# A change to a kernel

A Trainium2 kernel in raw Bass. Each change is traced through the code before it is run; then its result is given, and at the end why.

## The inputs

From the reference program:

~~~python
D_MODEL = 1024
BATCH = 1
SEQ = 256
DEPTH = 2
CHUNK = 64
D_MIX = 1024
RWKV_HEADS = 6
RWKV_HEAD_DIM = 64
RWKV_WIDTH = 384
DECAY_LORA = 64
ICLR_LORA = 64
GATE_LORA = 128
RWKV_IN = 1408
RWKV_GN_EPS = 64e-5
S5_GROUPS = 16
S5_GROUP_CH = 16
S5_WIDTH = 256
S5_STATE = 64
S5_MIN_STEP = 1e-3
S5_MAX_STEP = 1e-1
ATTN_HEADS = 6
ATTN_HEAD_DIM = 64
ATTN_WIDTH = 384
LEFT_CHUNKS = 8
BAND_CHUNKS = 9
BAND = 576
MAX_REL = 128
N_IN = 2816
D_FF = 2816
N_EXPERTS = 8
TOP_K = 2
N_DENSE_LAYERS = (DEPTH + 1) // 2
N_MOE_LAYERS = DEPTH // 2
RMS_EPS = 1e-6
kernel_name = 'hybrid_chunk_streaming_block'
~~~

The reference program's inputs, by name, type and shape:

~~~text
x: float32 [1, 256, 1024]
norm_mix_pre: float32 [2, 1024]
norm_mix_post: float32 [2, 1024]
norm_ffn_pre: float32 [2, 1024]
norm_ffn_post: float32 [2, 1024]
w_in: float32 [2, 1024, 2816]
w_out: float32 [2, 1024, 1024]
rwkv_mu: float32 [2, 1408]
rwkv_w0: float32 [2, 384]
rwkv_w_up: float32 [2, 64, 384]
rwkv_a0: float32 [2, 384]
rwkv_a_up: float32 [2, 64, 384]
rwkv_g_up: float32 [2, 128, 384]
rwkv_k_k: float32 [2, 384]
rwkv_k_a: float32 [2, 384]
rwkv_r_k: float32 [2, 6, 64]
rwkv_ln_w: float32 [2, 384]
rwkv_ln_b: float32 [2, 384]
s5_a_re: float32 [2, 16, 64]
s5_a_im: float32 [2, 16, 64]
s5_log_step: float32 [2, 16]
s5_b_re: float32 [2, 16, 64, 16]
s5_b_im: float32 [2, 16, 64, 16]
s5_c_re: float32 [2, 16, 16, 64]
s5_c_im: float32 [2, 16, 16, 64]
s5_d: float32 [2, 16, 16]
s5_w_glu: float32 [2, 256, 256]
s5_b_glu: float32 [2, 256]
s5_norm: float32 [2, 256]
attn_rel_bias: float32 [2, 6, 257]
attn_norm: float32 [2, 384]
ffn_w_gate: float32 [1, 1024, 2816]
ffn_w_up: float32 [1, 1024, 2816]
ffn_w_down: float32 [1, 2816, 1024]
moe_router: float32 [1, 1024, 8]
moe_w_gate: float32 [1, 8, 1024, 2816]
moe_w_up: float32 [1, 8, 1024, 2816]
moe_w_down: float32 [1, 8, 2816, 1024]
~~~

## The kernel

This version passes the check below. Parts that the changes do not touch are left out, as marked.

~~~python
from contextlib import ExitStack
import numpy as np
import concourse.bass as bass
from concourse import mybir
F32 = mybir.dt.float32
F32R = mybir.dt.float32r
ALU = mybir.AluOpType
ACT = mybir.ActivationFunctionType
AX = mybir.AxisListType
P = 128
D = 1024
S = 256
NT = S // P
KD = D // P
LAYERS = 2
EXPERTS = 8
MORE = 3
COLUMNS = EXPERTS + MORE + 1
F = 2816
FC = 256
CHUNKS = F // FC
WIN = 2816
WT = WIN // P
UNIT = 2048
UNITS = 7
USES = []
for _i in range(CHUNKS + 2):
    USES += [(_i, 0), (_i, 1)] if _i < CHUNKS else []
    USES += [(_i - 2, 2)] if _i >= 2 else []
NUSES = len(USES)
SPLIT_PLACE = [0, 1, 2, 3] * 3 + [0, 1, 2] * 3 + [0, 1, 2, 3] * 3
AHEAD = 3
assert NUSES == len(SPLIT_PLACE) == 33
EPS = 1e-6
GN_EPS = 64e-5
NEG_HALF_EXP = -0.6065306597126334
TWO_PI = 6.283185307179586
TWO_PI_HI = 6.28125
TWO_PI_LO = TWO_PI - TWO_PI_HI
ROUND = 12582912.0
GELU_C = 0.7978845608028654
COLS = {}
_at = 0
for _name, _n in [("mix_pre", 8), ("ffn_pre", 8), ("mu", 11), ("w0", 3), ("a0", 3), ("k_k", 3), ("k_a", 3),
                  ("r_k", 3), ("ln_w", 3), ("ln_b", 3), ("s5_d", 2), ("b_glu", 2), ("s5_norm", 2),
                  ("attn_norm", 3), ("a_re", 8), ("a_im", 8), ("log_step", 8)]:
    COLS[_name] = (_at, _n)
    _at += _n
NCOL = _at
LEVELS = 7
CONST = {}
_at = 0
for _name, _n in [("ident", 128), ("ones", 128), ("ones_head", 128), ("masks", 256), ("level", LEVELS * 128),
                  ("scan", 256), ("iota", 128)]:
    CONST[_name] = (_at, _n)
    _at += _n
NCONST = _at
def constants():
    i = np.arange(P)
    s, t = i[:, None], i[None, :]
    strict, incl = (s < t), (s <= t)
    level = [((s // (2 * m)) == (t // (2 * m))) & (s % (2 * m) < m) & (t % (2 * m) >= m)
             for m in (1 << np.arange(LEVELS))]
    scan = np.ones((P, S))
    scan[:, ::P] = 0
    parts = [np.eye(P), np.ones((P, P)), (s // 64) == (t // 64), strict, incl, *level, scan,
             np.broadcast_to(i, (P, P))]
    return np.concatenate([np.asarray(a, np.float32) for a in parts], axis=1)
ARENA = {}
def _place(start, items):
    at = start
    for name, n in items:
        ARENA[name] = (at, n)
        at += n
    return at
RING_END = UNITS * UNIT
_end = _place(RING_END, [
    ("x", NT * D), ("hT", KD * S), ("hn", NT * D), ("const", NCONST), ("cols", NCOL), ("b_blk", 512),
    ("c_blk", 512), ("w_glu", 512), ("lora", 384), ("g_up", 384), ("E", 4096), ("act", 1152),
    ("small", 320), ("router", 64)])
SCRATCH = _end
_end = _place(SCRATCH, [("kh", 768), ("bh", 768), ("pT", 11 * 257 + 1), ("pm", 2816), ("a", 768), ("lw", 768),
                        ("c", 768), ("qkT", 1536), ("vA", 768), ("bias", 2304), ("s", 1536),
                        ("PT", 1536), ("aO", 768)])
MIX_END = SCRATCH + 18432
assert _end <= MIX_END
ARENA_END = _place(MIX_END, [("natural", 2304), ("bonus", 768), ("g", 768)])
# ... lines 88 to 102 left out
SMALL = {}
# ... lines 104 to 112 left out
    def __init__(self):
        self.at = {}
        self.per = {}
        self.final = False
class Engine:
    def __init__(self, name, sems, steps):
        self.name, self.sems, self.steps = name, sems, steps
        self.count, self.part, self.i, self.start = 0, "before", None, 0
    def step(self, name=None):
        self.count += 1
        if name is not None:
            self.steps.at[name] = (self.name, self.count, self.part)
        return self.sems[self.name], 1
    def enter(self, i):
        self.part, self.i, self.start = "loop", i, self.count
    def leave(self, total):
        self.steps.per[self.name] = self.count - self.start
        self.part, self.i, self.count = "after", total, self.start
    def value(self, engine, value, part, back=0):
        if part != "before":
            value = value + self.steps.per.get(engine, 1) * (self.i - back)
        return self.sems[engine], value
    def last(self):
        part = self.part
        if part != "before" and self.count == self.start:
            part = "loop"
        return self.value(self.name, self.count, part)
    def at(self, name, back=0):
        if name not in self.steps.at and self.steps.final:
            raise KeyError(name)
        engine, value, part = self.steps.at.get(name, ("pe", 1 << 12, "before"))
        return self.value(engine, value, part, back)
def build(nc, steps, io):
    ctx = ExitStack()
    with ctx:
        arena = ctx.enter_context(nc.sbuf_tensor("arena", [P, SCRATCH], F32))
        with nc.sbuf_tensor("scratch", [P, ARENA_END - SCRATCH], F32) as scratch:
            pass
        split = ctx.enter_context(nc.sbuf_tensor("split", [P, 4, 2, UNIT], F32R))
        hTr = ctx.enter_context(nc.sbuf_tensor("hTr", [P, 2, KD, S], F32R))
        actTr = ctx.enter_context(nc.sbuf_tensor("actTr", [P, 2, 2, 2, P], F32R))
        ps = ctx.enter_context(nc.psum_tensor("ps", [P, 8, 512], F32))
        sems = {n: ctx.enter_context(nc.semaphore(f"{n}_done")) for n in ("pe", "act", "dve", "pool")}
        unit_filled = [ctx.enter_context(nc.semaphore(f"unit_filled{i}")) for i in range(UNITS)]
        x_loaded = ctx.enter_context(nc.semaphore("x_loaded"))
        const_loaded = ctx.enter_context(nc.semaphore("const_loaded"))
        params_loaded = ctx.enter_context(nc.semaphore("params_loaded"))
        bias_loaded = ctx.enter_context(nc.semaphore("bias_loaded"))
        gain_loaded = ctx.enter_context(nc.semaphore("gain_loaded"))
        router_loaded = ctx.enter_context(nc.semaphore("router_loaded"))
        out_stored = ctx.enter_context(nc.semaphore("out_stored"))
        def V(name, *dims):
            at, n = ARENA[name]
            size = int(np.prod(dims)) if dims else n
            a = arena[:, at:at + size] if at < SCRATCH else scratch[:, at - SCRATCH:at - SCRATCH + size]
            if len(dims) > 1:
                names = "abcd"[:len(dims)]
                a = a.rearrange(f"p ({' '.join(names)}) -> p {' '.join(names)}", **dict(zip(names, dims)))
            return a
        def C(name):
            at, n = CONST[name]
            return V("const")[:, at:at + n]
        def col(name, i=None):
            at, n = COLS[name]
            c = V("cols")
            return c[:, at:at + n] if i is None else c[:, at + i:at + i + 1]
        def sm(name, i=None, n=1):
            at, k = SMALL[name]
            s = V("small")
            return s[:, at:at + k] if i is None else s[:, at + i:at + i + n]
        def unit(i):
            return arena[:, i * UNIT:(i + 1) * UNIT]
        x, hT, hn = V("x", NT, D), V("hT", KD, S), V("hn", NT, D)
        ident, ones, ones_head = C("ident"), C("ones"), C("ones_head")
        E = V("E", 2, 8, S)
        pT, pm = V("pT", 11, 257), V("pm", 11, S)
        AR = V("AR", 3, NT, 2, P)
        kh, bh = V("kh", 3, S), V("bh", 3, S)
        natural = V("natural", 3, NT, 384)
        MAT = V("MAT", 12, 4, P)
        T, TT, Pm, Am = (V(n, 2, 6, P) for n in ("T", "TT", "Pm", "Am"))
        act_buf = V("act")[:, 0:1024].rearrange("p (a b) -> p a b", a=4)
        uT, qkT, vA = V("uT", 2, S), V("qkT", 6, S), V("vA", NT, 384)
        def bc(a, n):
            return a.unsqueeze(2).to_broadcast([P, a.shape[1], n])
        ffn_sum, hTe, y_sb = V("ffn_sum", NT, D), V("hTe", KD, P), V("y")
        disp, gated, gatedT = V("disp", NT, P), V("gated", NT, P), V("gatedT", NT, P)
        slot_of, gate_of = V("slot_of", NT, COLUMNS), V("gate_of", NT, COLUMNS)
        passes_at = ARENA["small"][0] + SMALL["passes"][0]
        passes = arena[0:1, passes_at:passes_at + 17].bitcast(mybir.dt.int32)
        block = ctx.enter_context(nc.Block())
        statics = []
        for L in range(LAYERS):
            statics += [("win", L, g) for g in range(WT // 2)] + [("wout", L, g) for g in range(KD // 2)]
            if L == 0:
                statics += [("ffn", 0, k) for k in range(NUSES)]
        assert len(statics) % UNITS == 0
        number = {u: k for k, u in enumerate(statics)}
        def place(kind, L, g):
            return number[(kind, L, g)] % UNITS
        def filled(kind, L, g):
            k = number[(kind, L, g)]
            return unit_filled[k % UNITS], 16 * (k // UNITS + 1)
        def filled_of_pass(k, i):
            per_pass = len(range(k % UNITS, NUSES, UNITS))
            return unit_filled[k % UNITS], 16 * (len(statics) // UNITS + k // UNITS + 1) + i * (16 * per_pass)
        def before(k, places):
            same = [q for q in range(NUSES) if places[q] == places[k]]
            earlier = [q for q in same if q < k]
            return (earlier[-1], 0) if earlier else (same[-1], 1)
        turn_before = {USES.index((max(j - 1, 0), 2)) if j else USES.index((2, 0)): j for j in range(CHUNKS)}
        LAST_GATE_UP = USES.index((CHUNKS - 1, 1))
        TURN_GATED, GATHER = 2, 8
        GATED_TURNED = USES.index((TURN_GATED + 1, 0))
        def split_last(k):
            return SPLIT_PLACE[(k + AHEAD) % NUSES] == SPLIT_PLACE[k]
        ring_place = [k % UNITS for k in range(NUSES)]
        @block.sync
        def _(sp):
            en = Engine("sp", sems, steps)
            sp.dma_start(V("x", NT, D), io["x"].rearrange("(n p) d -> p n d", p=P)).then_inc(x_loaded, 16)
            sp.dma_start(V("const"), io["const"]).then_inc(const_loaded, 16)
            def params(L):
                for k, name in enumerate(["cols", "b_blk", "c_blk", "w_glu", "lora", "g_up"]):
                    sp.dma_start(V(name), io[name][L]).then_inc(params_loaded, 16)
            params(0)
            sp.dma_start(V("router"), io["router"]).then_inc(router_loaded, 16)
            for k, (kind, L, g) in enumerate(statics):
                if (kind, L, g) == ("win", 1, 0):
                    sp.wait_ge(*en.at("0 ffn hT low 7"))
                    sp.wait_ge(*en.at("0 mix used params"))
                    params(1)
                if (kind, L, g) == ("ffn", 0, UNITS):
                    sp.wait_ge(*en.at("0 mix post gained"))
                    sp.dma_start(V("ffn_gain"), io["ffn_post"][0:1].to_broadcast([P, D])).then_inc(gain_loaded, 16)
                if k >= UNITS:
                    sp.wait_ge(*en.at("%s %d %d read" % statics[k - UNITS]))
                source = {"win": io["w_in"][L], "wout": io["w_out"][L], "ffn": io["ffn"]}[kind]
                sp.dma_start(unit(k % UNITS), source[g]).then_inc(unit_filled[k % UNITS], 16)
                if (kind, g) == ("wout", KD // 2 - 1):
                    sp.wait_ge(*en.at(f"{L} s5 scratch free"))
                    sp.dma_start(V("bias"), io["bias"][L]).then_inc(bias_loaded, 16)
                    sp.dma_start(V("mix_gain"), io["mix_post"][L:L + 1].to_broadcast([P, D])).then_inc(gain_loaded, 16)
            for k in range(UNITS):
                sp.wait_ge(*en.at("%s %d %d read" % statics[len(statics) - UNITS + k]))
                sp.dma_start(unit(k), io["moe"][k]).then_inc(unit_filled[k], 16)
            sp.wait_ge(*en.at("logits psum"))
            sp.dma_start(V("ffn_gain"), io["ffn_post"][1:2].to_broadcast([P, D])).then_inc(gain_loaded, 16)
            sp.wait_ge(*en.at("passes"))
            sp.wait_ge(*en.at(f"first split {AHEAD - 1}"))
            total = sp.value_load(passes[:, 16:17], min_val=EXPERTS, max_val=EXPERTS + MORE)
            def rest(expert):
                for k in range(UNITS, NUSES):
                    sp.wait_ge(*en.at(f"moe split {k - UNITS}", back=2 if k - UNITS < AHEAD else 1))
                    sp.dma_start(unit(k % UNITS), io["moe"][expert * NUSES + k]).then_inc(unit_filled[k % UNITS], 16)
            with sp.Fori(1, total) as i:
                en.enter(i)
                rest(sp.value_load(passes[:, bass.ds(i - 1, 1)], min_val=0, max_val=EXPERTS - 1))
                expert = sp.value_load(passes[:, bass.ds(i, 1)], min_val=0, max_val=EXPERTS - 1)
                for k in range(UNITS):
                    sp.wait_ge(*en.at(f"moe split {before(k, ring_place)[0]}", back=1))
                    sp.dma_start(unit(k), io["moe"][expert * NUSES + k]).then_inc(unit_filled[k], 16)
            en.leave(total)
            rest(sp.value_load(passes[:, bass.ds(total - 1, 1)], min_val=0, max_val=EXPERTS - 1))
            for k in range(AHEAD):
                sp.wait_ge(*en.at(f"moe split {before(k, ring_place)[0]}", back=1))
                sp.dma_start(unit(k)[:, 0:16], io["moe"][k][:, 0:16]).then_inc(unit_filled[k], 16)
            sp.wait_ge(*en.at("final"))
            sp.dma_start(io["out"].rearrange("(n p) d -> p n d", p=P), x).then_inc(out_stored, 16)
            sp.wait_ge(out_stored, 16)
        @block.tensor
        def _(t):
            pe = Engine("pe", sems, steps)
            def mm(out, lhsT, rhs, start=True, stop=True, **kw):
                return nc.tensor.matmul(out, lhsT, rhs, start=start, stop=stop, **kw)
            reader = {}
            def take(banks, by):
                for b in banks:
                    for r in reader.get(b, ()):
                        t.wait_ge(*pe.at(r))
                    reader[b] = (by,) if isinstance(by, str) else tuple(by)
            def hidden(L, which):
                for c in range(KD):
                    take([c], f"{L} {which} hT low {c}" if (L, which) == (0, "ffn") else f"{L} {which} hT {c}")
                    for n in range(NT):
                        t.wait_ge(*pe.at(f"{L} {which} hn {n}"))
                        last = nc.tensor.transpose(ps[:, c, n * P:(n + 1) * P], hn[:, n, c * P:(c + 1) * P], ident)
                    last.then_inc(*pe.step(f"{L} {which} hT psum {c}"))
            def ffn(tag, tiles, after=lambda i: None):
                parts, loop = CHUNKS * tiles, pe.part == "loop"
                k = 0
                def same(p):
                    return (p - 2, 0) if p >= 2 else (parts - 1 - (parts - 1 - p) % 2, 1)
                for i in range(CHUNKS + 2):
                    for half in range(2 if i < CHUNKS else 0):
                        t.wait_ge(*pe.at(f"{tag} split {k}", back=1 if loop and k < AHEAD else 0))
                        w = split[:, SPLIT_PLACE[k], :, :].rearrange("p a (c m) -> p a c m", c=4)
                        for n in range(tiles):
                            p = i * tiles + n
                            if half == 0 and (p >= 2 or loop):
                                q, back = same(p)
                                t.wait_ge(*pe.at(f"{tag} act {q}", back=back))
                            for c in range(4):
                                for a, b in ((0, 0), (0, 1), (1, 0)):
                                    last = mm(ps[:, p % 2, :], hTr[:, a, 4 * half + c, n * P:(n + 1) * P], w[:, b, c, :],
                                              start=(half == 0 and c == 0 and (a, b) == (0, 0)),
                                              stop=(half == 1 and c == 3 and (a, b) == (1, 0)), skip_group_check=True)
                            last.then_inc(*pe.step(f"{tag} gate_up {p}" if half else None))
                        steps.at[f"{tag} used {k}"] = ("pe", pe.count, pe.part)
                        k += 1
                    after(i)
                    for n in range(tiles if 1 <= i <= CHUNKS else 0):
                        p = (i - 1) * tiles + n
                        t.wait_ge(*pe.at(f"{tag} act {p}"))
                        if p >= 2 or loop:
                            q, back = same(p)
                            t.wait_ge(*pe.at(f"{tag} actT {q}", back=back))
                        for m in range(2):
                            last = nc.tensor.transpose(ps[:, 2 + p % 2, m * P:(m + 1) * P],
                                                       act_buf[:, p % 2, m * P:(m + 1) * P], ident)
                        last.then_inc(*pe.step(f"{tag} turned {p}"))
                    if i < 2:
                        continue
                    t.wait_ge(*pe.at(f"{tag} split {k}"))
                    w = split[:, SPLIT_PLACE[k], :, :].rearrange("p a (m d) -> p a m d", m=2)
                    if loop and i == 2:
                        t.wait_ge(*pe.at("moe summed 1"))
                    for n in range(tiles):
                        p = (i - 2) * tiles + n
                        t.wait_ge(*pe.at(f"{tag} actT {p}"))
                        for m in range(2):
                            for a, b in ((0, 0), (0, 1), (1, 0)):
                                for h in range(2):
                                    last = mm(ps[:, 4 + 2 * n + h, :], actTr[:, p % 2, a, m, :],
                                              w[:, b, m, h * 512:(h + 1) * 512],
                                              start=(i == 2 and m == 0 and (a, b) == (0, 0)),
                                              stop=(i == CHUNKS + 1 and m == 1 and (a, b) == (1, 0)),
                                              skip_group_check=True)
                        last.then_inc(*pe.step(f"{tag} down {p}"))
                    steps.at[f"{tag} used {k}"] = ("pe", pe.count, pe.part)
                    k += 1
            def gather(tag):
                for b in range(2):
                    for c in range(4 * b, 4 * b + 4):
                        for n in range(NT):
                            last = mm(ps[:, 6 + b, (c % 4) * P:(c % 4 + 1) * P], hn[:, n, c * P:(c + 1) * P],
                                      disp[:, n, :], start=(n == 0), stop=(n == NT - 1))
                    last.then_inc(*pe.step(f"{tag} gathered {b}"))
            def scatter(tag):
                t.wait_ge(*pe.at("moe y taken", back=1))
                t.wait_ge(*pe.at("moe hTe 1", back=1))
                for q in range(4):
                    n, h = q // 2, q % 2
                    mm(ps[:, 4 + q, :], gatedT[:, n, :], y_sb[:, h * 512:(h + 1) * 512]
                       ).then_inc(*pe.step(f"{tag} scattered {q}"))
            def experts():
                t.wait_ge(*pe.at("disp built"))
                gather("first")
                t.wait_ge(*pe.at("first hT low"))
                t.wait_ge(*pe.at(f"first split {AHEAD - 1}"))
                t.wait_ge(*pe.at("no outputs"))
                total = t.value_load(passes[:, 16:17], min_val=EXPERTS, max_val=EXPERTS + MORE)
                with t.Fori(0, total) as i:
                    pe.enter(i)
                    t.wait_ge(*pe.at("moe hT low", back=1))
                    def after(i):
                        if i == 0:
                            scatter("moe")
                        if i == TURN_GATED:
                            t.wait_ge(*pe.at("moe summed 3"))
                            for n in range(NT):
                                last = nc.tensor.transpose(ps[:, 6, n * P:(n + 1) * P], gated[:, n, :], ident)
                            last.then_inc(*pe.step("moe gated turned"))
                        if i == GATHER:
                            t.wait_ge(*pe.at("moe disp built"))
                            t.wait_ge(*pe.at("moe gatedT"))
                            gather("moe")
# ... lines 390 to 392 left out
            def win_tile(L, f):
                return unit(place("win", L, f // 2))[:, (f % 2) * D:(f % 2 + 1) * D].rearrange("p (c m) -> p c m", c=KD)
            t.wait_ge(const_loaded, 16)
            for L in range(LAYERS):
# ... lines 397 to 483 left out
                for n in range(NT):
# ... lines 485 to 494 left out
                    PT = V("PT", 3, 4, P)
# ... lines 496 to 543 left out
                def six(out_bank, lhs, rhs, step):
                    for h in range(6):
                        last = mm(ps[:, out_bank + h // 4, (h % 4) * P:(h % 4 + 1) * P], lhs(h), rhs(h),
                                  start=True, stop=True)
                    last.then_inc(*pe.step(step))
# ... lines 549 to 634 left out
                if L == 0:
                    t.wait_ge(*pe.at("0 ffn hT low 7"))
                    ffn("ffn", NT)
                    reader = {4: ("ffn y0 taken",), 5: ("ffn y0 taken",), 6: ("ffn y1 taken",), 7: ("ffn y1 taken",),
# ... lines 639 to 642 left out
                    take([0], "logits")
                    for n in range(NT):
                        for c in range(KD):
                            last = mm(ps[:, 0, n * 8:n * 8 + 8], hT[:, c, n * P:(n + 1) * P], router[:, c, :],
                                      start=(c == 0), stop=(c == KD - 1))
                    last.then_inc(*pe.step("logits psum"))
                    sel = V("sel", NT, EXPERTS)
                    earlier = C("masks")[:, 0:P]
                    take([1], "ranks")
                    t.wait_ge(*pe.at("sel"))
                    mm(ps[:, 1, 0:8], earlier, sel[:, 0, :])
                    mm(ps[:, 1, 8:16], earlier, sel[:, 1, :], stop=False)
                    mm(ps[:, 1, 8:16], ones, sel[:, 0, :], start=False)
                    mm(ps[:, 1, 16:24], ones, sel[:, 0, :], stop=False)
                    mm(ps[:, 1, 16:24], ones, sel[:, 1, :], start=False).then_inc(*pe.step("ranks psum"))
                    experts()
        @block.scalar
        def _(a):
            act = Engine("act", sems, steps)
            fn = nc.scalar.activation
            def rms(L, which):
                if L == 0 and which == "mix":
                    a.wait_ge(x_loaded, 16)
                for n in range(NT):
                    if not (L == 0 and which == "mix"):
                        a.wait_ge(*act.at(f"{L} x ready {which} {n}"))
                    a.wait_ge(*act.last())
                    fn(V("act")[:, 0:D], x[:, n, :], ACT.Square, accum_out=sm("ss", n)).then_inc(*act.step(f"{L} {which} ss {n}"))
                a.wait_ge(*act.at(f"{L} {which} ss mean"))
                a.wait_ge(*act.last())
                fn(sm("sq"), sm("v"), ACT.Sqrt).then_inc(*act.step(f"{L} {which} root"))
                for c in range(KD):
                    a.wait_ge(*act.at(f"{L} {which} hT psum {c}"))
                    a.wait_ge(*act.last())
                    fn(hTr[:, 0, c, :] if (L, which) == (0, "ffn") else hT[:, c, :], ps[:, c, 0:S], ACT.Copy,
                                scale=col("mix_pre" if which == "mix" else "ffn_pre", c)).then_inc(*act.step(f"{L} {which} hT {c}"))
            def high(tag, name, k, i=None):
                if tag == "moe":
                    if i is None:
                        a.wait_ge(*filled_of_pass(k, 0))
                    else:
                        a.wait_ge(*filled_of_pass(k, i))
                    source = unit(k % UNITS)
                else:
                    a.wait_ge(*filled("ffn", 0, k))
                    source = unit(place("ffn", 0, k))
                q, back = before(k, SPLIT_PLACE)
                if act.part == "loop" or back == 0:
                    a.wait_ge(*act.at(f"{tag} used {q}", back=back if k >= AHEAD else 0))
                fn(split[:, SPLIT_PLACE[k], 0, :], source, ACT.Copy).then_inc(
                    *act.step(f"{name} high {k}"))
            def ffn(tag, tiles, i=None):
                parts, loop = CHUNKS * tiles, act.part == "loop"
                def ahead(k):
                    u = k + AHEAD
                    if u < NUSES:
                        high(tag, tag, u, i)
                    elif loop:
                        high(tag, tag, u - NUSES, i + 1)
                if loop:
                    fn(sm("fr", 0, 1), sm("fr", 0, 1), ACT.Silu).then_inc(*act.step())
                for k in range(NUSES):
                    chunk, third = USES[k]
                    if not split_last(k):
                        ahead(k)
                    for n in range(tiles if third == 1 else 0):
                        p = chunk * tiles + n
                        a.wait_ge(*act.at(f"{tag} gate_up {p}"))
                        if p >= 2:
                            a.wait_ge(*act.at(f"{tag} act {p - 2}"))
                        elif loop:
                            a.wait_ge(*act.at(f"{tag} act {parts - 1}", back=1))
                        fn(act_buf[:, 2 + p % 2, :], ps[:, p % 2, 0:FC], ACT.Silu).then_inc(*act.step(f"{tag} silu {p}"))
                    for n in range(tiles if k in turn_before else 0):
                        p = turn_before[k] * tiles + n
                        a.wait_ge(*act.at(f"{tag} turned {p}"))
                        if p >= 2:
                            a.wait_ge(*act.at(f"{tag} down {p - 2}"))
                        elif loop:
                            a.wait_ge(*act.at(f"{tag} down {parts - 1}", back=1))
                        fn(actTr[:, p % 2, 0, :, :], ps[:, 2 + p % 2, 0:2 * P].rearrange("p (a b) -> p a b", a=2),
                           ACT.Copy).then_inc(*act.step(f"{tag} actT high {p}"))
                    if loop and k == GATED_TURNED:
                        a.wait_ge(*act.at("moe gated turned"))
                        a.wait_ge(*act.at("moe scattered 3"))
                        fn(gatedT, ps[:, 6, 0:2 * P].rearrange("p (a b) -> p a b", a=2), ACT.Copy
                           ).then_inc(*act.step("moe gatedT"))
                    if loop and k == LAST_GATE_UP + 1:
                        a.wait_ge(*act.at("moe hTe 1"))
                        a.wait_ge(*act.at(f"moe used {LAST_GATE_UP}"))
                        fn(hTr[:, 0, :, 0:P], hTe, ACT.Copy).then_inc(*act.step("moe hT high"))
                    if split_last(k):
                        ahead(k)
            for L in range(LAYERS):
                a.wait_ge(params_loaded, 96 * (L + 1))
                rms(L, "mix")
                a.wait_ge(*act.last())
                fn(sm("lr", 0, 8), col("log_step"), ACT.Exp).then_inc(*act.step(f"{L} step"))
                a.wait_ge(*act.at(f"{L} half angle"))
                a.wait_ge(*act.last())
                fn(sm("sn", 0, 8), sm("t1", 0, 8), ACT.Sin).then_inc(*act.step())
                a.wait_ge(*act.at(f"{L} half co-angle"))
                a.wait_ge(*act.last())
                fn(sm("cs", 0, 8), sm("t2", 0, 8), ACT.Sin).then_inc(*act.step(f"{L} sines"))
                a.wait_ge(*act.at(f"{L} log r"))
                a.wait_ge(*act.last())
                fn(sm("r", 0, 8), sm("r", 0, 8), ACT.Exp).then_inc(*act.step(f"{L} r"))
                for f in range(0, 19, 2):
                    a.wait_ge(*act.at(f"{L} proj psum {f}"))
                    dst = pT[:, f, 1:257] if f < 11 else uT[:, f - 11, :] if f < 13 else qkT[:, f - 13, :]
                    a.wait_ge(*act.last())
                    fn(dst, ps[:, f % 8, 0:S], ACT.Copy).then_inc(*act.step(f"{L} proj {f}"))
                a.wait_ge(*act.at(f"{L} vA psum 0"))
                a.wait_ge(*act.last())
                fn(vA[:, 0, :], ps[:, 3, 0:384], ACT.Copy).then_inc(*act.step(f"{L} vA 0"))
                a.wait_ge(*act.at(f"{L} shifted 9"))
                a.wait_ge(*act.last())
                fn(pm[0:64, 9, :], pm[0:64, 9, :], ACT.Tanh).then_inc(*act.step(f"{L} w_lo tanh"))
                a.wait_ge(*act.at(f"{L} shifted 10"))
                a.wait_ge(*act.last())
                fn(pm[:, 10, :], pm[:, 10, :], ACT.Tanh, scale=0.5).then_inc(*act.step(f"{L} g_lo tanh"))
                a.wait_ge(*act.at(f"{L} halved"))
                for q in range(3):
                    a.wait_ge(*act.at(f"{L} decay psum {q}"))
                    a.wait_ge(*act.last())
                    fn(V("lw", 3, S)[:, q, :], ps[:, q, 0:S], ACT.Tanh, scale=0.5, bias=sm("half", q)).then_inc(*act.step(f"{L} decay {q}"))
                for q in range(3):
                    a.wait_ge(*act.at(f"{L} rate psum {q}"))
                    a.wait_ge(*act.last())
                    fn(V("a", 3, S)[:, q, :], ps[:, 3 + q, 0:S], ACT.Tanh, scale=0.5, bias=sm("half", 3 + q)).then_inc(*act.step(f"{L} rate {q}"))
                a.wait_ge(*act.at(f"{L} g psum"))
                a.wait_ge(*act.last())
                fn(V("g"), ps[:, 6:8, :].rearrange("p a b -> p (a b)")[:, 0:768], ACT.Copy).then_inc(*act.step(f"{L} g"))
                a.wait_ge(*act.at(f"{L} kk"))
                a.wait_ge(*act.last())
                fn(V("e2"), V("kkn"), ACT.Square).then_inc(*act.step(f"{L} kk squared"))
                a.wait_ge(*act.at(f"{L} kk sum out"))
                a.wait_ge(*act.last())
                fn(V("e2"), V("e2"), ACT.Sqrt).then_inc(*act.step(f"{L} kk root"))
                a.wait_ge(*act.at(f"{L} c centred"))
                a.wait_ge(*act.last())
                fn(V("e1"), V("c"), ACT.Exp).then_inc(*act.step(f"{L} grown"))
                a.wait_ge(*act.at(f"{L} r~"))
                a.wait_ge(*act.last())
                fn(V("e1"), V("lw"), ACT.Exp).then_inc(*act.step(f"{L} grown before"))
                a.wait_ge(*act.at(f"{L} b k"))
# ... lines 789 to 807 left out
                for n in range(NT):
                    keys = (n + 1) * P
                    sprob = V("s", 6, keys)
                    a.wait_ge(*act.at(f"{L} max {n}"))
                    for h in range(6):
                        a.wait_ge(*act.last())
                        fn(sprob[:, h, :], sprob[:, h, :], ACT.Exp, bias=sm("rmax", h),
                                    accum_out=sm("rsum", h)).then_inc(*act.step(f"{L} probs {n}" if h == 5 else None))
                    PT = V("PT", 3, 4, P)
                    for k, m in enumerate([6, 7, 0] if n else [6, 7]):
                        a.wait_ge(*act.at(f"{L} PT psum {n} {m}"))
                        w = 4 if n or k == 0 else 2
                        a.wait_ge(*act.last())
                        fn(PT[:, k, 0:w, :], ps[:, m, 0:w * P].rearrange("p (a b) -> p a b", a=w), ACT.Copy).then_inc(*act.step(f"{L} PT {n} {m}"))
# ... lines 822 to 864 left out
                a.wait_ge(*act.at(f"{L} mixing over"))
                for k in range(AHEAD):
                    high(("ffn", "moe")[L], ("ffn", "first")[L], k)
                for n in range(NT):
                    a.wait_ge(*act.at(f"{L} out psum {n}"))
# ... lines 870 to 878 left out
                else:
# ... lines 880 to 886 left out
                    a.wait_ge(*act.last())
                    fn(hTr[:, 0, :, 0:P], hTe, ACT.Copy).then_inc(*act.step("first hT high"))
                    a.wait_ge(*act.at("passes"))
                    total = a.value_load(passes[:, 16:17], min_val=EXPERTS, max_val=EXPERTS + MORE)
# ... lines 891 to 907 left out
        def _(v):
            dve = Engine("dve", sems, steps)
            ve = nc.vector
            def tt(out, a0, a1, op, step=None):
                v.wait_ge(*dve.last())
                ve.tensor_tensor(out, a0, a1, op).then_inc(*dve.step(step))
            def ts(out, a0, s1, s2, op0, op1=None, step=None):
                v.wait_ge(*dve.last())
                (ve.tensor_scalar(out, a0, s1, s2, op0, op1) if op1 is not None
                         else ve.tensor_scalar(out, a0, s1, None, op0)).then_inc(*dve.step(step))
            def stt(out, a0, s, a1, op0, op1, step=None):
                v.wait_ge(*dve.last())
                ve.scalar_tensor_tensor(out=out, in0=a0, scalar=s, in1=a1, op0=op0, op1=op1).then_inc(*dve.step(step))
            def rstd(L, what, ssname, rootname, width, n=None):
                for s in ssname:
                    v.wait_ge(*dve.at(s))
                s = (lambda k: sm(k)) if n is None else (lambda k: sm(k, n))
                ts(s("v"), s("ss"), 1.0 / width, EPS, ALU.mult, ALU.add, what)
                v.wait_ge(*dve.at(rootname))
                v.wait_ge(*dve.last())
                ve.reciprocal(s("rstd"), s("sq")).then_inc(*dve.step())
            def normed(L, which):
                rstd(L, f"{L} {which} ss mean", [f"{L} {which} ss {n}" for n in range(NT)], f"{L} {which} root", D)
                for n in range(NT):
                    ts(hn[:, n, :], x[:, n, :], sm("rstd", n), None, ALU.mult, None, f"{L} {which} hn {n}")
            def table(L):
                th, st, r = sm("theta", 0, 8), sm("lr", 0, 8), sm("r", 0, 8)
                sn, cs, t0, t1, t2 = (sm(k, 0, 8) for k in ("sn", "cs", "t0", "t1", "t2"))
                v.wait_ge(*dve.at(f"{L} step"))
                tt(th, col("a_im"), st, ALU.mult)
                ts(t0, th, 1.0 / TWO_PI, ROUND, ALU.mult, ALU.add)
                ts(t0, t0, ROUND, None, ALU.subtract)
                stt(th, t0, -TWO_PI_HI, th, ALU.mult, ALU.add)
                stt(th, t0, -TWO_PI_LO, th, ALU.mult, ALU.add)
                ts(t1, th, 0.5, None, ALU.mult, None, f"{L} half angle")
                ts(t2, t1, -1.0, None, ALU.mult)
                tt(t2, t1, t2, ALU.max)
                ts(t2, t2, -1.0, TWO_PI / 4, ALU.mult, ALU.add, f"{L} half co-angle")
                ts(t0, col("a_re"), -1e-4, None, ALU.min)
                tt(r, t0, st, ALU.mult, f"{L} log r")
                v.wait_ge(*dve.at(f"{L} sines"))
                tt(t1, sn, sn, ALU.mult)
                stt(sn, sn, 2.0, cs, ALU.mult, ALU.mult)
                ts(cs, t1, -2.0, 1.0, ALU.mult, ALU.add)
                v.wait_ge(*dve.at(f"{L} r"))
                are, aim, fr, fi, u0, u1 = t0, col("a_im"), sm("fr"), sm("fi"), sm("u0"), sm("u1")
                tt(u0, r, cs, ALU.mult)
                ts(u0, u0, 1.0, None, ALU.subtract)
                tt(u1, r, sn, ALU.mult)
                tt(fr, u0, are, ALU.mult)
                tt(t1, u1, aim, ALU.mult)
                tt(fr, fr, t1, ALU.add)
                tt(fi, u1, are, ALU.mult)
                tt(t1, u0, aim, ALU.mult)
                tt(fi, fi, t1, ALU.subtract)
                tt(t1, are, are, ALU.mult)
                tt(t2, aim, aim, ALU.mult)
                tt(t1, t1, t2, ALU.add)
                v.wait_ge(*dve.last())
                ve.reciprocal(t1, t1).then_inc(*dve.step())
                tt(fr, fr, t1, ALU.mult)
                tt(fi, fi, t1, ALU.mult)
                cb = V("c_blk", 2, 8, 32)
                s0, s1, s2 = (V("natural")[:, k * 256:(k + 1) * 256].rearrange("p (a b) -> p a b", a=8)
                              for k in range(3))
                tt(s0, cb[:, 0], bc(fi, 32), ALU.mult)
                tt(s1, cb[:, 1], bc(fi, 32), ALU.mult)
                tt(s2, cb[:, 0], bc(fr, 32), ALU.mult)
                tt(cb[:, 0], s2, s1, ALU.subtract)
                tt(s1, cb[:, 1], bc(fr, 32), ALU.mult)
                stt(cb[:, 1], s1, -1.0, s0, ALU.mult, ALU.subtract, f"{L} c scaled")
            def low(tag, name, k):
                source = unit(place("ffn", 0, k) if tag == "ffn" else k % UNITS)
                v.wait_ge(*dve.at(f"{name} high {k}"))
                tt(split[:, SPLIT_PLACE[k], 1, :], source, split[:, SPLIT_PLACE[k], 0, :], ALU.subtract,
                   f"{name} split {k}")
                steps.at[f"{tag} 0 {k} read"] = ("dve", dve.count, dve.part)
            def ffn(tag, tiles, at_use):
                parts, loop = CHUNKS * tiles, dve.part == "loop"
                def ahead(k):
                    u = k + AHEAD
                    if u < NUSES or loop:
                        low(tag, tag, u % NUSES)
                for k in range(NUSES):
                    chunk, third = USES[k]
                    if not split_last(k):
                        ahead(k)
                    for n in range(tiles if third == 1 else 0):
                        p = chunk * tiles + n
                        v.wait_ge(*dve.at(f"{tag} silu {p}"))
                        if p >= 2:
                            v.wait_ge(*dve.at(f"{tag} turned {p - 2}"))
                        elif loop:
                            v.wait_ge(*dve.at(f"{tag} turned {parts - 1}", back=1))
                        tt(act_buf[:, p % 2, :], act_buf[:, 2 + p % 2, :], ps[:, p % 2, FC:2 * FC], ALU.mult,
                           f"{tag} act {p}")
                    for n in range(tiles if k in turn_before else 0):
                        p = turn_before[k] * tiles + n
                        v.wait_ge(*dve.at(f"{tag} actT high {p}"))
                        tt(actTr[:, p % 2, 1, :, :], ps[:, 2 + p % 2, 0:2 * P].rearrange("p (a b) -> p a b", a=2),
                           actTr[:, p % 2, 0, :, :], ALU.subtract, f"{tag} actT {p}")
                    at_use(k)
                    if split_last(k):
                        ahead(k)
            def dispatch(i, name):
                for n in range(NT):
                    at = slot_of[:, n, bass.ds(i, 1)] if dve.part == "loop" else slot_of[:, n, i:i + 1]
                    gate = gate_of[:, n, bass.ds(i, 1)] if dve.part == "loop" else gate_of[:, n, i:i + 1]
                    ts(disp[:, n, :], C("iota"), at, None, ALU.is_equal, None)
                    ts(gated[:, n, :], C("iota"), at, gate, ALU.is_equal, ALU.mult, name)
            def gathered(tag):
                for b in range(2):
                    v.wait_ge(*dve.at(f"{tag} gathered {b}"))
                    tt(hTe[:, 4 * b:4 * b + 4, :], ps[:, 6 + b, :].rearrange("p (c t) -> p c t", c=4),
                       bc(col("ffn_pre")[:, 4 * b:4 * b + 4], P), ALU.mult, f"{tag} hTe {b}")
            def route():
                v.wait_ge(*dve.at("logits psum"))
                lg, lg3 = sm("lg"), sm("lg").rearrange("p (n e) -> p n e", n=NT)
                v.wait_ge(*dve.last())
                ve.tensor_copy(lg, ps[:, 0, 0:16]).then_inc(*dve.step("logits"))
                for n in range(NT):
                    v.wait_ge(*dve.last())
                    ve.max(sm("m8", 8 * n, 8), sm("lg", 8 * n, 8)).then_inc(*dve.step())
                m8 = sm("m8").rearrange("p (n e) -> p n e", n=NT)
                second = m8[:, :, 1:2].to_broadcast([P, NT, EXPERTS])
                sel, eq, cum, prod = (V(k, NT, EXPERTS) for k in ("sel", "eq", "cum", "prod"))
                pick = V("pick")
                tt(sel, lg3, second, ALU.is_gt)
                tt(eq, lg3, second, ALU.is_equal)
                v.wait_ge(*dve.last())
                ve.tensor_reduce(pick, sel, AX.X, ALU.add).then_inc(*dve.step())
                for n in range(NT):
                    v.wait_ge(*dve.last())
                    ve.tensor_tensor_scan(cum[:, n, :], ones[:, 0:8], eq[:, n, :], 0.0, ALU.mult, ALU.add
                                          ).then_inc(*dve.step())
                tt(cum, cum, bc(pick, EXPERTS), ALU.add)
                stt(eq, cum, 2.0, eq, ALU.is_le, ALU.mult)
                tt(sel, sel, eq, ALU.add, "sel")
                tt(sm("g1"), m8[:, :, 1], m8[:, :, 0], ALU.subtract, "gate in")
                tt(lg3, lg3, m8[:, :, 0:1].to_broadcast([P, NT, EXPERTS]), ALU.subtract, "lg shifted")
                v.wait_ge(*dve.at("gate exp"))
                ts(sm("g1"), sm("g1"), 1.0, None, ALU.add)
                v.wait_ge(*dve.last())
                ve.reciprocal(sm("g1"), sm("g1")).then_inc(*dve.step())
                v.wait_ge(*dve.at("lg exp"))
                tt(lg3, lg3, bc(sm("g1"), EXPERTS), ALU.mult)
                tt(lg3, lg3, sel, ALU.mult)
                v.wait_ge(*dve.at("ranks psum"))
                v.wait_ge(*dve.last())
                ve.tensor_copy(V("rank"), ps[:, 1, 0:24]).then_inc(*dve.step("ranks"))
                rank, count = V("rank")[:, 0:16].rearrange("p (n e) -> p n e", n=NT), V("rank")[:, 16:24]
                v.wait_ge(*dve.last())
                ve.memset(V("slot_of"), -1.0).then_inc(*dve.step())
                v.wait_ge(*dve.last())
                ve.memset(V("gate_of"), 0.0).then_inc(*dve.step())
                stt(rank, rank, 1.0, sel, ALU.add, ALU.mult)
                ts(slot_of[:, :, 0:EXPERTS], rank, 1.0, None, ALU.subtract)
# ... lines 1065 to 1095 left out
            def hT_low(name):
                v.wait_ge(*dve.at(f"{name} hT high"))
                tt(hTr[:, 1, :, 0:P], hTe, hTr[:, 0, :, 0:P], ALU.subtract, f"{name} hT low")
            def summed(tag, which):
                for q in which:
                    n, h = q // 2, q % 2
                    v.wait_ge(*dve.at(f"{tag} scattered {q}"))
                    part = ffn_sum[:, n, h * 512:(h + 1) * 512]
                    tt(part, part, ps[:, 4 + q, :], ALU.add, f"{tag} summed {q}")
            def experts():
# ... lines 1106 to 1115 left out
                with v.Fori(0, total) as i:
                    dve.enter(i)
                    def at_use(k):
                        if 2 <= k < 6:
                            summed("moe", [k - 2])
                        if k == GATED_TURNED:
                            v.wait_ge(*dve.at("moe gated turned"))
                            dispatch(i + 1, "moe disp built")
                        if USES[k] == (GATHER - 2, 2):
                            gathered("moe")
                        if k == LAST_GATE_UP + 1:
                            hT_low("moe")
                    ffn("moe", 1, at_use)
                dve.leave(total)
                summed("last", range(4))
            for L in range(LAYERS):
# ... lines 1132 to 1159 left out
                v.wait_ge(*dve.at(f"{L} kk sum"))
                ts(flat["e2"], ps[:, 0:2, :].rearrange("p a b -> p (a b)")[:, 0:768], 1e-24, None, ALU.max, None,
                   f"{L} kk sum out")
                v.wait_ge(*dve.at(f"{L} kk root"))
# ... lines 1164 to 1252 left out
                for n in range(NT):
# ... lines 1254 to 1264 left out
                    v.wait_ge(*dve.last())
                    ve.tensor_reduce(sm("rmax", 0, 6), sprob, AX.X, ALU.max).then_inc(*dve.step())
                    ts(sm("rmax", 0, 6), sm("rmax", 0, 6), -1.0, None, ALU.mult, None, f"{L} max {n}")
                    v.wait_ge(*dve.at(f"{L} probs {n}"))
                    v.wait_ge(*dve.last())
# ... lines 1270 to 1329 left out
                steps.at[f"{L} mix used params"] = ("dve", dve.count, dve.part)
                for k in range(AHEAD):
                    low(("ffn", "moe")[L], ("ffn", "first")[L], k)
                rstd(L, f"{L} post ss mean", [f"{L} post square {n}" for n in range(NT)], f"{L} post root", D)
                v.wait_ge(gain_loaded, 16 + 32 * L)
# ... lines 1335 to 1343 left out
                if L == 0:
                    for c in range(KD):
                        v.wait_ge(*dve.at(f"0 ffn hT {c}"))
                        stt(hTr[:, 1, c, :], ps[:, c, 0:S], col("ffn_pre", c), hTr[:, 0, c, :], ALU.mult, ALU.subtract,
                            f"0 ffn hT low {c}")
                    ffn("ffn", NT, lambda k: None)
                    for n in range(NT):
# ... lines 1351 to 1367 left out
        def _(g):
            pool = Engine("pool", sems, steps)
            def tt(out, a0, a1, op, step=None):
                g.wait_ge(*pool.last())
                nc.gpsimd.tensor_tensor(out, a0, a1, op).then_inc(*pool.step(step))
            for L in range(LAYERS):
                g.wait_ge(*pool.at(f"{L} c scaled"))
                g.wait_ge(*pool.last())
                nc.gpsimd.memset(E[:, 0, :, 0:1], 1.0).then_inc(*pool.step())
                g.wait_ge(*pool.last())
                nc.gpsimd.memset(E[:, 1, :, 0:1], 0.0).then_inc(*pool.step())
                g.wait_ge(*pool.last())
                nc.gpsimd.tensor_copy(E[:, 0, :, 1], sm("cs", 0, 8)).then_inc(*pool.step())
                g.wait_ge(*pool.last())
                nc.gpsimd.tensor_copy(E[:, 1, :, 1], sm("sn", 0, 8)).then_inc(*pool.step(f"{L} E"))
                m = 2
                w0, w1 = V("natural")[:, 0:1016].rearrange("p (a b) -> p a b", a=8), \
                    V("natural")[:, 1024:2040].rearrange("p (a b) -> p a b", a=8)
                while m < S:
                    for first in (True, False):
                        a0, b0 = (slice(m - 1, m), 1) if first else (slice(1, m), m)
                        out = slice(m, m + 1) if first else slice(m + 1, 2 * m)
                        n = out.stop - out.start
                        br, bi = (E[:, q, :, b0:b0 + 1].to_broadcast([P, 8, n]) for q in range(2))
                        ar, ai = E[:, 0, :, a0], E[:, 1, :, a0]
                        o0, o1 = w0[:, :, 0:n], w1[:, :, 0:n]
                        tt(o0, ar, br, ALU.mult)
                        tt(o1, ai, bi, ALU.mult)
                        tt(E[:, 0, :, out], o0, o1, ALU.subtract)
                        tt(o0, ar, bi, ALU.mult)
                        tt(o1, ai, br, ALU.mult)
                        tt(E[:, 1, :, out], o0, o1, ALU.add, f"{L} E")
                    m *= 2
                for lv in range(1, LEVELS):
                    for n in range(NT):
                        g.wait_ge(*pool.at(f"{L} Pm psum {lv - 1} {n}"))
                        if lv == 1:
                            g.wait_ge(*pool.at(f"{L} T 0 {n}"))
                        level = C("level")[:, lv * P:(lv + 1) * P].unsqueeze(1).to_broadcast([P, 6, P])
                        tt(Am[:, n], MAT[:, n * 6:n * 6 + 6, 0, :], level, ALU.mult, f"{L} Am {lv} {n}")
def kernel(**inputs):
    import concourse.bacc as _bacc
    from concourse.bass_utils import run_bass_kernel_spmd as _run
    L = LAYERS
    i = {k: np.asarray(v) for k, v in inputs.items()}
    def tiles(a, n):
        return a.reshape(L, n, P).transpose(0, 2, 1)
    def groups(a):
        return a.reshape(L, 8, P).transpose(0, 2, 1)
    cols = np.concatenate([
        tiles(i["norm_mix_pre"], 8), tiles(i["norm_ffn_pre"], 8), tiles(i["rwkv_mu"], 11), tiles(i["rwkv_w0"], 3),
# ... lines 1419 to 1434 left out
    def ffn(gate, up, down):
        n = gate.shape[0]
        gu = np.stack([gate.reshape(n, KD, P, CHUNKS, FC), up.reshape(n, KD, P, CHUNKS, FC)], axis=4)
        gu = gu.transpose(0, 3, 2, 1, 4, 5).reshape(n, CHUNKS, P, KD * 512)
        dn = down.reshape(n, CHUNKS, 2, P, D).transpose(0, 1, 3, 2, 4).reshape(n, CHUNKS, P, 2 * D)
        chunks = np.concatenate([gu, dn], axis=3).reshape(n, CHUNKS, P, 3, UNIT).transpose(0, 1, 3, 2, 4)
        chunks = chunks.reshape(n, NUSES, P, UNIT)[:, [3 * c + third for c, third in USES]]
        return chunks.reshape(n * NUSES, P, UNIT)
    arrays = {
        "x": i["x"].reshape(S, D),
# ... lines 1445 to 1463 left out
    for _ in range(2):
        nc = _bacc.Bacc("TRN2", target_bir_lowering=False, num_devices=1)
        io = {k: nc.dram_tensor(f"in_{k}", a.shape, mybir.dt.from_np(a.dtype), kind="ExternalInput").ap()
              for k, a in arrays.items()}
        io["out"] = nc.dram_tensor("out_0", (S, D), F32, kind="ExternalOutput").ap()
        build(nc, steps, io)
        steps.final = True
    r = _run(nc, [{f"in_{k}": a for k, a in arrays.items()}], core_ids=[0])
    return r.results[0]["out_0"].reshape(1, S, D)
~~~

## The check

Each version is built for the chip and then run in the instruction-level simulator with its race detector on. The run must end, and the outputs must be finite and agree with the reference within bounds. A version can fail by a data race, a semaphore race, a deadlock, NaN or inf, wrong values, a read of memory that it has not written, or a refusal by the build. The simulator fills memory that was never written with NaN and refuses most reads of bytes that still belong to an earlier tile.

## Change 1, to the kernel above

~~~diff
--- before.py
+++ after.py
@@ -29,7 +29,7 @@
     USES += [(_i - 2, 2)] if _i >= 2 else []
 NUSES = len(USES)
 SPLIT_PLACE = [0, 1, 2, 3] * 3 + [0, 1, 2] * 3 + [0, 1, 2, 3] * 3
-AHEAD = 3
+AHEAD = 4
 assert NUSES == len(SPLIT_PLACE) == 33
 EPS = 1e-6
 GN_EPS = 64e-5
@@ -224,8 +224,10 @@
         LAST_GATE_UP = USES.index((CHUNKS - 1, 1))
         TURN_GATED, GATHER = 2, 8
         GATED_TURNED = USES.index((TURN_GATED + 1, 0))
-        def split_last(k):
-            return SPLIT_PLACE[(k + AHEAD) % NUSES] == SPLIT_PLACE[k]
+        splits_after = {k: [] for k in range(NUSES)}
+        for u in range(AHEAD, NUSES + AHEAD):
+            q = max(q for q in range(u) if (SPLIT_PLACE * 2)[q] == (SPLIT_PLACE * 2)[u])
+            splits_after[q if q < LAST_GATE_UP else min(q + 1, NUSES - 1)].append(u)
         ring_place = [k % UNITS for k in range(NUSES)]
         @block.sync
         def _(sp):
@@ -693,18 +695,10 @@
                     *act.step(f"{name} high {k}"))
             def ffn(tag, tiles, i=None):
                 parts, loop = CHUNKS * tiles, act.part == "loop"
-                def ahead(k):
-                    u = k + AHEAD
-                    if u < NUSES:
-                        high(tag, tag, u, i)
-                    elif loop:
-                        high(tag, tag, u - NUSES, i + 1)
                 if loop:
                     fn(sm("fr", 0, 1), sm("fr", 0, 1), ACT.Silu).then_inc(*act.step())
                 for k in range(NUSES):
                     chunk, third = USES[k]
-                    if not split_last(k):
-                        ahead(k)
                     for n in range(tiles if third == 1 else 0):
                         p = chunk * tiles + n
                         a.wait_ge(*act.at(f"{tag} gate_up {p}"))
@@ -731,8 +725,11 @@
                         a.wait_ge(*act.at("moe hTe 1"))
                         a.wait_ge(*act.at(f"moe used {LAST_GATE_UP}"))
                         fn(hTr[:, 0, :, 0:P], hTe, ACT.Copy).then_inc(*act.step("moe hT high"))
-                    if split_last(k):
-                        ahead(k)
+                    for u in splits_after[k]:
+                        if u < NUSES:
+                            high(tag, tag, u, i)
+                        elif loop:
+                            high(tag, tag, u - NUSES, i + 1)
             for L in range(LAYERS):
                 a.wait_ge(params_loaded, 96 * (L + 1))
                 rms(L, "mix")
@@ -984,14 +981,8 @@
                 steps.at[f"{tag} 0 {k} read"] = ("dve", dve.count, dve.part)
             def ffn(tag, tiles, at_use):
                 parts, loop = CHUNKS * tiles, dve.part == "loop"
-                def ahead(k):
-                    u = k + AHEAD
-                    if u < NUSES or loop:
-                        low(tag, tag, u % NUSES)
                 for k in range(NUSES):
                     chunk, third = USES[k]
-                    if not split_last(k):
-                        ahead(k)
                     for n in range(tiles if third == 1 else 0):
                         p = chunk * tiles + n
                         v.wait_ge(*dve.at(f"{tag} silu {p}"))
@@ -1007,8 +998,9 @@
                         tt(actTr[:, p % 2, 1, :, :], ps[:, 2 + p % 2, 0:2 * P].rearrange("p (a b) -> p a b", a=2),
                            actTr[:, p % 2, 0, :, :], ALU.subtract, f"{tag} actT {p}")
                     at_use(k)
-                    if split_last(k):
-                        ahead(k)
+                    for u in splits_after[k]:
+                        if u < NUSES or loop:
+                            low(tag, tag, u % NUSES)
             def dispatch(i, name):
                 for n in range(NT):
                     at = slot_of[:, n, bass.ds(i, 1)] if dve.part == "loop" else slot_of[:, n, i:i + 1]
~~~

### Trace

1. The diff, in order.
   - `AHEAD` goes from 3 to 4. It sets the prologue loops `for k in range(AHEAD)` on ACT and DVE, the wait name `first split {AHEAD - 1}`, the `back` choice in `high` and in `rest`, and the tail DMAs.
   - `split_last` gives way to the table `splits_after`, keyed by use, which holds the splits issued after that use. It touches the four places of `split`, the seven ring units and `unit_filled`.
   - ACT `ffn`: `ahead` is removed, and `high` is now called at the end of each k from the table.
   - DVE `ffn`: the same for `low`, after `at_use(k)`.

2. Numbers for `USES`. i=0 and i=1 give two uses each (k=0..3). i=2..10 give three each (k=4..30). i=11 and i=12 give one each (k=31, 32). The total is 33, so the assert holds. `LAST_GATE_UP`, the index of (10, 1), is 29. `SPLIT_PLACE` is 0,1,2,3 repeated for k=0..11, then 0,1,2 repeated for k=12..20, then 0,1,2,3 repeated for k=21..32.

3. The table, by hand, from `q = max(q for q in range(u) if ...)`.
   - u=4 to 11 have q=0 to 7.
   - u=12, 13, 14 (places 0, 1, 2) have q=8, 9, 10.
   - u=15, 16, 17 have q=12, 13, 14, and u=18, 19, 20 have q=15, 16, 17.
   - u=21, 22, 23 have q=18, 19, 20.
   - u=24 has place 3. Places at k=12..23 never name 3, so q=11.
   - u=25 has q=21, and so on. u=33..36 (places 0..3 again) have q=29, 30, 31, 32. The clamp moves them to keys 30, 31, 32, 32. u=32 has q=28.

   The keys therefore give `splits_after[11] = [24]`, while split 15 follows use 12, split 16 follows use 13 and split 17 follows use 14. Split 24 is issued before splits 15 to 23.

4. Are the prologue splits legal for a fourth place? `before(3, SPLIT_PLACE)` finds no earlier use of place 3 and returns back=1. In `high`, `act.part` is "before", so no `used` wait is emitted. The step names `ffn high 3`, `ffn split 3`, `first high 3` and `first split 3` are created by the loops to 4, and the waits ask for `first split 3`, so no name is missing. The engines and operands are those of splits 0..2.

5. Does writing place 3 in the prologue hit bytes still in use? `split` is allocated after `scratch` was released, so it overlays that area. Place 3 is floats 12288..16383 of it. Previously the prologue filled places 0..2 only, and place 3 was written in `ffn` at k=0. ACT waits for `mixing over` first, which covers mixing data. Where `mix_gain` lies is among the left-out arena lines, so a new overlap with it cannot be settled here.

6. Do the early trips of the static `ffn` run? At k=0 ACT ends with `high(4)`, which waits `ffn used 0`. PE use 0 needs only `ffn split 0`, from the prologue, and the hT. At k=1 ACT waits gate_up of parts 0 and 1, which need split 1. At k=4 it waits `turned` 0 and 1; PE reaches those after uses 2 and 3, both prologue splits. At k=6 it waits `turned` 2, 3 and `down` 0, 1. PE use 6 needs split 6, issued at k=2, and actT 0, 1, issued at k=4. No cycle forms here, and k reaches 10, where split 14 is issued.

7. Can the ring supply split 24 at k=11? `statics` holds 15 entries for layer 0 (11 win, 4 wout), then 33 ffn, then 15, a total of 63. So ("ffn", 0, 24) is number 39: unit 39 % 7 = 4, and `filled` returns `unit_filled[4]`, 16 * (39 // 7 + 1) = 96. Fills of unit 4 are numbers 4, 11, 18, 25, 32, 39, each adding 16. The value is 80 before number 39, so the wait can be met only by that DMA.

8. What does that DMA wait for? The sync queue runs `if k >= UNITS: sp.wait_ge(*en.at("%s %d %d read" % statics[k - UNITS]))`. For k=39 this is statics[32] = ("ffn", 0, 17), hence the name `ffn 0 17 read`. `low` records it as DVE's count after split 17's subtraction. The sync stream is also in program order, so it stops earlier still: number 37 (ffn 22) waits `ffn 0 15 read`.

9. Who performs split 15 or 17? On ACT, `high` 15 is in `splits_after[12]` and `high` 17 in `splits_after[14]`, both after k=11 in program order. ACT at k=11 is on `a.wait_ge(*filled("ffn", 0, 24))`, and its later instructions cannot pass that wait. On DVE, `low` 24 at k=11 waits `ffn high 24`, with `low` 15 behind it. The PM page of the Trainium skill on PSUM ("PSUM — Partial Sum Buffer") calls the ScalarE and VectorE queues strict FIFO, so neither can run a later split early.

10. Could ring space bridge it? When k=11 starts, splits 0..14 are issued. Their reads allow DMAs for ffn uses up to 14 + 7 = 21. Use 24 needs three more, which need reads 15, 16 and 17. The cycle is: ACT `high` 24 → fill of number 39 → read of ffn 17 → DVE `low` 17 → ACT `high` 17 → behind ACT `high` 24. No value of timing breaks it. The old schedule issued u=k+3, so split 24 came at k=21, well after read 17.

11. Step 8 and the moe loop, briefly. `rest` waits `moe split {k - UNITS}` for unit k, so fill 24 waits `moe split 17` there as well, while ACT would ask for fill 24 at k=11. The same cycle would recur. The wrap splits 33..36 sit at keys 30..32, and `back=2 if k - UNITS < AHEAD` matches four splits made one trip earlier. These places are not reached.

12. Weighing. The possible overlap of place 3 with post-stage data rests on unseen lines and stays open. The cycle over split 24 is certain on every schedule, in layer 0's `ffn` at k=11. The forecast is a hang: ACT, DVE, sync and then PE (waiting for split 15) stand still.

Verdict before the run: it deadlocks (chance of passing: 2 in 100).

### Result

The version deadlocked.

~~~text
DeadlockException: Deadlock detected!
simulate(): machine quiescent with 9 timeline(s) still parked — deadlock:
  Core 0: DVE waits for ACT, ACT waits for SP, SP waits for DVE.
  The program has branches, so an instruction said to be still to come may never run.
  Core 0: DVE is stuck at I-6745 (EventSemaphore, just before kernel.py:910): act_done (Sem101) is 146 and must be >= 147. ACT I-5127 (Activation, kernel.py:694) would add 1, but comes 1 instruction after I-5126, where ACT is stuck; 232 more instructions would add to it.
  Core 0: ACT is stuck at I-5126 (EventSemaphore, just before kernel.py:694): unit_filled4 (Sem108) is 80 and must be >= 96. SP I-138 (DMACopy, kernel.py:253) would add 16, but comes 2 instructions after I-134, where SP is stuck; 13 more instructions would add to it.
  Core 0: SP is stuck at I-134 (DMACopy, kernel.py:253): dve_done (Sem102) is 283 and must be >= 287. DVE I-6746 (TensorTensor, kernel.py:910) would add 1, but comes 1 instruction after I-6745, where DVE is stuck; 441 more instructions would add to it.
  Core 0: PE is stuck at I-2375 (Matmult, kernel.py:333): dve_done (Sem102) is 283 and must be >= 285. DVE I-6746 (TensorTensor, kernel.py:910) would add 1, but comes 1 instruction after I-6745, where DVE is stuck; 441 more instructions would add to it.
  Core 0: PL is stuck at I-8496 (EventSemaphore, just before kernel.py:1368): dve_done (Sem102) is 283 and must be >= 376. DVE I-6746 (TensorTensor, kernel.py:910) would add 1, but comes 1 instruction after I
~~~

## Trying a fix

Steps 3 and 7 to 10 found it: ACT wants `unit_filled4` 96, SP wants `dve_done` 287, and DVE wants `act_done` 147 for split 24, issued after use 11. Splits must stay in use order; bounding `q` by `u - AHEAD` orders both engines. The message's end is cut.

~~~diff
--- before.py
+++ after.py
@@ -227,5 +227,5 @@
         splits_after = {k: [] for k in range(NUSES)}
         for u in range(AHEAD, NUSES + AHEAD):
-            q = max(q for q in range(u) if (SPLIT_PLACE * 2)[q] == (SPLIT_PLACE * 2)[u])
+            q = max(u - AHEAD, max(q for q in range(u) if (SPLIT_PLACE * 2)[q] == (SPLIT_PLACE * 2)[u]))
             splits_after[q if q < LAST_GATE_UP else min(q + 1, NUSES - 1)].append(u)
         ring_place = [k % UNITS for k in range(NUSES)]
~~~

Only split 24 moves, from key 11 to key 20 behind split 23, so ACT and DVE issue every split in order, at most four uses ahead, inside the seven ring units. The static refills and those of the moe loop can then follow. The keys 30 to 32 and the back counts agree with four early splits. The remaining risk is place 3 overlapping layer 1 data whose addresses are left out. A pass is the likelier outcome. Chance of passing: 87 in 100.

The patched version passed the check.

The run confirms that the order of split 24 was the fault and shows no second one; the patched version was not run on a chip. The patch cures it, keeps `AHEAD = 4`, and leaves the other keys alone. "Splits must stay in use order" is too strong: the refill of use 24 needs the read of use 17, so key 14, behind split 17, meets the ring's rule. Key 20 gives up that earlier slot, which was not run.

## Why change 1 failed

The rule comes from the code: SP refills the seven units in program order, each after the read of the use that held its unit before, so no split may wait for a use whose refill, or one before it, needs a read queued behind that split. Before the change, `u = k + AHEAD` kept ring order. A chip would hang too, since these are real semaphore waits and the queues are strict FIFO; not run.

The trace in hindsight. The forecast was right. Steps 3 and 7 to 10 decided it, and the message confirms the cycle they give.

One false detail is in step 12, "PE (waiting for split 15)". PE needs 285, which is `actT` 6, asked for before turning part 8; split 15 is 287.

Step 5 rested on left-out arena lines. The patched version keeps `AHEAD = 4` and the prologue write of place 3 and passed, so the simulator found no fault there. Step 11's recurrence in the moe loop was not reached.

To carry over. When a reordered schedule draws from a ring filled in a fixed order, list the consumption order for every index where the place pattern changes, and check that no item is awaited ahead of a read that its refill, or any refill queued before it, needs.
